# A change to a kernel

A Trainium2 kernel in Tile. Each change is traced through the code before it is run; then its result is given, and at the end why.

## The inputs

From the reference program:

~~~python
D_MODEL = 1024
BATCH = 1
SEQ = 256
DEPTH = 2
N_MIXERS = 2
PLE_DIM = 256
FFN_HIDDEN = ((8 * D_MODEL // 3 + 255) // 256) * 256
DA_HEADS = 8
DA_HEAD_DIM = D_MODEL // (2 * DA_HEADS)
Q_BLOCK = 128
NA_HEADS = 16
NA_HEAD_DIM = D_MODEL // NA_HEADS
GRID_W = 64
NA_KR = 8
NA_KC = 16
NORM_EPS = 1e-6
SUBLN_EPS = 1e-5
N_HEADS = 16
HEAD_DIM = D_MODEL // N_HEADS
HD = N_HEADS * HEAD_DIM
D_FF = ((8 * D_MODEL + 3 * 256 - 1) // (3 * 256)) * 256
BLOCK_Q = 128
N_A = DEPTH // 2
N_B = DEPTH - N_A
EPS = 1e-6
_drawn_inputs = setup_inputs
def setup_inputs(seed=0):
    out = dict(first_inputs(seed))
    for name, value in second_inputs(seed + 1).items():
        if name != "x":
            out[name + "_2"] = value
    return out
def setup_inputs(seed=0):
    import zlib
    import numpy as np
    out = dict(_drawn_inputs(seed))
    spreads = {}
    factors = {'norm_ple': 5.791,
     'da_lambda_k1': 8.0,
     'da_lambda_q2': 8.0,
     'na_b_qkv': 3.836,
     'attn_norm_g_2': 2.789,
     'shared_norm_g_2': 3.397,
     'shared_b_f_2': 5.372,
     'shared_k_norm_g_2': 8.0,
     'fox_q_norm_g_2': 8.0,
     'ple_norm_g_2': 8.0}
    for name, (base, spread) in spreads.items():
        noise = np.random.default_rng([zlib.crc32(name.encode()), seed]).standard_normal(out[name].shape)
        drawn = base * np.exp(spread * noise) if base else spread * noise
        out[name] = __import__('jax').numpy.asarray(drawn.astype(out[name].dtype))
    for name, factor in factors.items():
        out[name] = (out[name] * factor).astype(out[name].dtype)
    return out
~~~

## The kernel

This version passes the check below. Parts that the changes do not touch are left out, as marked.

~~~python
import functools
import math
from contextlib import ExitStack
import concourse.bass as bass
import concourse.tile as tile
from concourse import mybir
from concourse.masks import make_identity
from concourse._compat import with_exitstack
F32 = mybir.dt.float32
F32R = mybir.dt.float32r
AF = mybir.ActivationFunctionType
ALU = mybir.AluOpType
AX = mybir.AxisListType
P = 128
S = 256
D = 1024
# ... lines 17 to 22 stand in the diff
BIG = 3.4e38
NEG = -1e30
LAM_INIT = 0.8 - 0.6 * math.exp(-0.3 * 0)
G_MIX, G_FFN, G_PLE, G_FIN = (0, 8), (16, 24), (32, 40), 48
G_ATT2, G_SH, G_FFN2, G_PLE2 = (56, 64), 72, (80, 88), (96, 104)
# ... lines 28 to 47 stand in the diff
            nc.scalar.activation(hi, src, AF.Identity, bias=bias),
            nc.vector.scalar_tensor_tensor(out=lo, in0=src, scalar=bias, in1=hi.bitcast(F32),
                                           op0=ALU.add, op1=ALU.subtract),
        )
    if scale is not None:
        return (
            nc.scalar.activation(hi, src, AF.Copy, scale=scale),
            nc.vector.scalar_tensor_tensor(out=lo, in0=src, scalar=scale, in1=hi.bitcast(F32),
                                           op0=ALU.mult, op1=ALU.subtract),
        )
    return (
        nc.scalar.activation(hi, src, AF.Copy),
        nc.vector.tensor_tensor(out=lo, in0=src, in1=hi.bitcast(F32), op=ALU.subtract),
    )
class Weights:
# ... lines 63 to 121 stand in the diff
    specs, C = [], {}
    def gain(i, k0):
        if i is None:
            return None
        def g(k):
            t = C["g_l2"] if i == G_L2 else gc[:, i : i + 8]
            return t[:, k0 + k : k0 + k + 1]
        return g
    def add(ap, cols, k0=0, k1=None, g=None):
        k1 = ap.shape[0] if k1 is None else k1
        for k in range(k0, k1, 4 * P):
            e = min(k1, k + 4 * P)
            specs.append(((e - k) // P, cols[1] - cols[0], [ap[k:e, cols[0] : cols[1]]],
                          gain(g, k // P)))
# ... lines 136 to 139 left out
    g512 = lambda i: (i * CG, i * CG + CG)
# ... lines 141 to 151 left out
        for cg in range(2):
            add(down, g512(cg))
        for cg in range(2):
# ... lines 155 to 162 left out
            wo = a["sb_w_o_2"][0] if i == 0 else a["fox_w_o_2"][0]
            gu = a["ffn_w_gu_2"][i]
            add_tail(wo, a["ple_w_proj_2"][i], (gu, 0), (gu, F), a["ffn_w_d_2"][i],
                     a["ple_w_gate_2"][i], G_FFN2[i], G_PLE2[i])
    def add256(ap, c, g):
        specs.append((8, 256, [ap[:, c : c + 256]], gain(g, 0)))
    for l in range(4):
# ... lines 170 to 191 stand in the diff
    h = []
    for t in range(2):
        ht = cst.tile([P, D], F32, tag=f"h{t}", name=f"h{t}")
        nc.scalar.dma_start(out=ht, in_=a["x"][0, t * P : (t + 1) * P, :])
        h.append(ht)
    gc = cst.tile([P, NG], F32, tag="gc", name="gc")
    nc.sync.dma_start(out=gc, in_=a["gains"])
    lrow = bp.tile([P, 4, 64], F32, tag="bias", name="lrow")
    nc.scalar.dma_start(out=lrow.rearrange("p a b -> p (a b)"),
                        in_=a["lam"].to_broadcast([P, 256]))
    W = Weights(nc, raw, whp, wlp, specs)
# ... lines 203 to 205 left out
    def nm(s):
        cnt[0] += 1
        return f"{s}_{cnt[0]}"
# ... lines 209 to 211 left out
    def utile(tag, shape, dt=F32):
        return up.tile(shape, dt, tag=tag, name=nm(tag), bufs=U_BUFS[tag])
    def pair(tag, shape):
        return utile(tag, shape, F32R), utile(tag, shape, F32R)
    def bank(tag):
        return psp.tile([P, 512], F32, tag=tag, name=nm("ps_" + tag), bufs=PS_BUFS[tag])
# ... lines 218 to 222 left out
    stile = lambda shape, dt=F32: st.tile(shape, dt, tag="st", name=nm("st"))
    small = lambda tag, n=1: sm.tile([P, 8], F32, tag=tag, name=nm(tag))[:, 0:n]
    split_out = functools.partial(split, nc)
    last_pow, last_mm = [None], [None]
    def power(v, n=1):
        return nc.gpsimd.tensor_tensor(out=v, in0=v, in1=mhalf[:, 0:n], op=ALU.pow)
    def norm_x(between=None):
        res = []
        bk = banks(["sc", "sc", "tr", "o"])
        for t in range(2):
            hi, lo = pair("x", [P, DC, P])
            for c4 in range(0, DC, 4):
# ... lines 235 to 238 left out
                for c in range(c4, c4 + 4, XP):
                    last = split_out(
# ... lines 241 to 245 left out
        return res
    def rstd_of(t):
        r = rp.tile([P, 2], F32, tag="rs", name=nm("rs"))
        for cg in range(2):
            nc.scalar.activation(junk, h[t][:, cg * CG : (cg + 1) * CG], AF.Square,
                                 accum_out=r[:, cg : cg + 1])
        r0 = r[:, 0:1]
        nc.gpsimd.tensor_tensor(out=r0, in0=r0, in1=r[:, 1:2], op=ALU.add)
        nc.gpsimd.tensor_scalar(r0, r0, 1.0 / D, EPS, op0=ALU.mult, op1=ALU.add)
# ... lines 255 to 267 stand in the diff
        return tuple(y[:, k0 : k0 + n, t * P : (t + 1) * P] for y in x)
    mm3_banks, mm4_banks = banks(["mm"]), banks(["mm", "mm", "mm", "kt"])
    def project(x, n=CG, bk=mm3_banks, by_t=False):
        w = W.take(2)
        res = [next(bk)[:, 0:n] for _ in range(2)]
        order = [(k, t) for k in range(2) for t in range(2)]
# ... lines 274 to 305 stand in the diff
    def constants():
        def const(tag, n, fill):
            c = cst.tile([P, n], F32, tag=tag, name=tag)
            nc.gpsimd.memset(c, fill)
            return c
        def select(ap, n, base, cm, step, fill):
            nc.gpsimd.affine_select(
                out=ap, in_=ap, pattern=[[step, n]], compare_op=ALU.is_ge, fill=fill, base=base,
# ... lines 314 to 330 left out
        ones = const("ones", P, 1.0)
# ... lines 332 to 342 left out
        sub8 = cst.tile([P, 1], F32, tag="sub8", name="sub8")
# ... lines 344 to 352 left out
        gqk8 = cst.tile([P, 1], F32, tag="gqk8", name="gqk8")
# ... lines 354 to 356 left out
        bfrow = cst.tile([P, NH], F32, tag="bfrow", name="bfrow")
# ... lines 358 to 367 left out
        C.update(ndist=ndist, wmask=wmask, smask=smask, cmask=cmask, ones=ones, tri_le=tri_le, nlam=nlam, sub8=sub8, bq8=bq8, gqk8=gqk8, bfrow=bfrow, rep=rep, g_l2=g_l2)
# ... lines 369 to 371 left out
        b = bp.tile([P, 2, 6, 64], F32, tag="bias", name=nm("nb"))
        for r2 in range(2):
# ... lines 374 to 386 left out
    def evac_each(scale, bias=None):
        def f(r, b, c0):
            for c in range(2):
# ... lines 390 to 392 left out
                else:
                    i = bias[1] + c0 + c
                    nc.scalar.activation(r[:, c], src, AF.Identity, scale=scale,
                                         bias=bias[0][:, i : i + 1])
        return f
    etile = lambda: ep.tile([P, 2, S], F32, tag="e", name=nm("e"))
    attile = lambda: atp.tile([P, 2, S], F32, tag="at", name=nm("at"))
    def scores(q, k):
        bs = [bank("sc"), bank("sc")]
        for t in range(2):
            for j in range(2):
                r0 = 64 * j
# ... lines 405 to 408 left out
    def exp_rows(b, bias, e, mn, ss, scale=-1.0):
        nc.vector.tensor_tensor_reduce(out=e, in0=b, in1=bias, scale=scale, scalar=BIG,
                                       op0=ALU.add, op1=ALU.min, accum_out=mn)
        nc.scalar.activation(e, e, AF.Exp, bias=mn, scale=-1.0, accum_out=ss)
    def diff_chunk(hd, q, k, v, oT):
        slope = 2.0 ** (-(hd + 1))
        bs = scores(q, k)
        es = [etile(), etile()]
        mn, ss, rr, cf = small("mn", 4), small("ss", 4), small("rr", 4), small("cf", 2)
        for t in range(2):
            for m in range(2):
# ... lines 420 to 425 stand in the diff
        nc.vector.scalar_tensor_tensor(out=cf, in0=s2[:, :, 0], scalar=C["nlam"], in1=r2[:, :, 1],
                                       op0=ALU.mult, op1=ALU.mult)
        for t in range(2):
            e = es[t]
            nc.vector.scalar_tensor_tensor(out=e[:, 0], in0=e[:, 1], scalar=cf[:, t : t + 1],
                                           in1=e[:, 0], op0=ALU.mult, op1=ALU.add)
        yield
        bt = bank("tr")
        btv = bt.rearrange("p (k q) -> p k q", k=2)
        for t in range(2):
            for c in range(2):
                nc.tensor.transpose(btv[:, c, t * P : (t + 1) * P],
# ... lines 438 to 462 stand in the diff
        bs = scores(q, k)
        mn, ss, rr = small("mn", 4), small("ss", 4), small("rr", 4)
        es = [etile(), etile()]
        for j in range(2):
            for t in range(2):
                i = 2 * j + t
# ... lines 469 to 474 stand in the diff
                i = 2 * j + t
                nc.vector.tensor_scalar(es[j][:, t], es[j][:, t], rr[:, i : i + 1], None,
                                        op0=ALU.mult)
        yield
        bo = bank("o")
        for j in range(2):
            bt = bank("tr")
            btv = bt.rearrange("p (k q) -> p k q", k=2)
            for t in range(2):
                for c in range(2):
                    nc.tensor.transpose(btv[:, c, t * P : (t + 1) * P],
# ... lines 486 to 498 stand in the diff
            b = bank("sc")
            nc.tensor.matmul(b[:, 0:P], qj[:, 0:P], kj[:, 0:P], start=True, stop=True)
            nc.tensor.matmul(b[:, P:384], qj[:, P:S], kj, start=True, stop=True)
            dg = b.rearrange("p (x c) -> p x c", c=S)[:, :, 0:P]
            nc.vector.tensor_tensor(out=dg, in0=dg,
# ... lines 504 to 511 stand in the diff
                nc.vector.tensor_tensor_scan(out=rev, data0=rev,
# ... lines 513 to 519 stand in the diff
            hd = 2 * hp + j
            r0 = 64 * j
            bt = bank("tr")
            for x in range(3):
# ... lines 524 to 540 stand in the diff
                                 s.rearrange("p h d -> p (h d)"), AF.Square)
            r = small("r", nh)
# ... lines 543 to 572 stand in the diff
        for j in range(2):
            b = bank("sc")
            nc.tensor.matmul(b[:, 0:P], q[0:66, j, 0:P], k[0:66, j, 0:P], start=True, stop=True)
            nc.tensor.matmul(b[:, S : 2 * S], q[0:66, j, P:S], k[0:66, j], start=True, stop=True)
            i = 2 * j
            exp_rows(b[:, 0:P], C["cmask"][:, P:S], es[j][:, 0, 0:P], mn[:, i : i + 1],
# ... lines 579 to 584 stand in the diff
            nc.vector.tensor_scalar(e[:, 0, 0:P], e[:, 0, 0:P], rr[:, 2 * j : 2 * j + 1], None,
                                    op0=ALU.mult)
            nc.vector.tensor_scalar(e[:, 1], e[:, 1], rr[:, 2 * j + 1 : 2 * j + 2], None,
                                    op0=ALU.mult)
        yield
        bo = bank("o")
        for j in range(2):
            hd = 2 * hp + j
            e = es[j]
            bt = bank("tr")
            nc.tensor.transpose(bt[:, 0:P], e[:, 0, 0:P], ident)
            nc.tensor.transpose(bt[:, P:S], e[:, 1, 0:P], ident)
# ... lines 597 to 622 stand in the diff
            ps = bank("mm")[:, 0:NH]
            nc.tensor.matmul(ps, C["tri_le"], ls[t], start=True, stop=t == 0)
            if t == 1:
                nc.tensor.matmul(ps, C["ones"], ls[0], start=False, stop=True)
            f = cst.tile([P, NH], F32, tag=f"fc{t}", name=f"fc{t}")
            nc.vector.tensor_copy(f, ps)
            fc.append(f)
        return fc
    def load_p(p_ap):
        pr = pxp.tile([P, 2, S], F32, tag="pr", name=nm("pr"))
        px = pxp.tile([P, 2, 2, S], F32R, tag="px", name=nm("px"))
        keep = tc.keep_in_program_order
        keep(nc.gpsimd.dma_start(out=pr, in_=p_ap.rearrange("(k p) s -> p k s", p=P)))
        keep(nc.scalar.activation(px[:, 0], pr, AF.Copy))
        keep(nc.vector.tensor_tensor(out=px[:, 1], in0=pr, in1=px[:, 0].bitcast(F32),
                                     op=ALU.subtract))
        return px[:, 0], px[:, 1]
    def ple_proj(x):
        w = W.take(1)[0]
        pj = [utile("pj", [P, D]) for _ in range(2)]
# ... lines 643 to 649 stand in the diff
    def add_h(t, cg, src):
        d = h[t][:, cg * CG : (cg + 1) * CG]
        nc.vector.tensor_tensor(out=d, in0=src, in1=d, op=ALU.add)
    def ffn(x, rs, extra):
        aTs = []
        bk = banks(["tr", "sc", "o", "sc"])
        for grp in range(6):
            aT = pair("a" if grp < 4 else "o", [P, 4, S])
# ... lines 658 to 666 left out
            for t in range(2):
# ... lines 668 to 675 left out
                dst = tuple(y[:, 0 : n // P, t * P : (t + 1) * P] for y in aT)
# ... lines 677 to 679 left out
        for cg in range(2):
            ps = [next(mm4_banks), next(mm4_banks)]
# ... lines 682 to 685 left out
            ws = W.take(3)
# ... lines 687 to 691 left out
    def ple(pj, last):
        x = norm_x()
        rs = [rstd_of(t) for t in range(2)]
        for cg in range(2):
            for t, ps in enumerate(project(x, bk=mm4_banks, by_t=True)):
                s = stile([P, CG])
                nc.scalar.activation(s, ps, AF.Sigmoid, scale=rs[t])
                nc.vector.tensor_tensor(out=s, in0=s, in1=pj[t][:, cg * CG : (cg + 1) * CG],
                                        op=ALU.mult)
                add_h(t, cg, s)
# ... lines 702 to 707 stand in the diff
            gf = []
            for cg in range(2):
                gt = bp.tile([P, CG], F32, tag="bias", name=nm("gf"))
                nc.gpsimd.dma_start(out=gt, in_=a["norm_final"][:, cg * CG : (cg + 1) * CG]
                                    .to_broadcast([P, CG]))
                gf.append(gt)
            rs = []
            for t in range(2):
# ... lines 716 to 720 left out
                r2 = rstd_of(t)
                nc.gpsimd.tensor_tensor(out=r2, in0=r2, in1=r1, op=ALU.mult)
                rs.append(r2)
        elif l == 3:
            x = norm_x()
            rs = [rstd_of(t) for t in range(2)]
        elif l == 0:
            order = ExitStack()
            def after(ins):
                for i in ins:
                    order.enter_context(tc.issue_after(i.ins))
            def between(t, last):
                after(last)
                if t == 0:
                    W.fetch()
                    after(W.last)
            with order:
                x = norm_x(between)
                rs = [rstd_of(t) for t in range(2)]
# ... lines 740 to 748 stand in the diff
                ek, chunk = evac_copy(1.0), diff_chunk
            elif l == 1:
                eq = evac_each(scale=0.125, bias=(C["bq8"], 0))
                ek = evac_each(scale=1.0, bias=(gc, G_BNA + 8))
                chunk = na_chunk
# ... lines 754 to 826 stand in the diff
        def extra(grp):
            if l == 0 and grp < 4:
                with tc.issue_after(last_pow[0].ins):
                    na_bias_prepare(2 * grp)
                    na_bias_prepare(2 * grp + 1)
        ffn(x, rs, extra)
# ... lines 833 to 869 left out
~~~

## The check

Each version is built for the chip and then run in the instruction-level simulator with its race detector on. The run must end, and the outputs must be finite and agree with the reference within bounds. A version can fail by a data race, a semaphore race, a deadlock, NaN or inf, wrong values, a read of memory that it has not written, or a refusal by the build. The simulator fills memory that was never written with NaN and refuses most reads of bytes that still belong to an earlier tile. Tile gives a tile its slot at its first write; tiles of one tag take their slots in the order in which the code first writes them, while other ready work may be reordered; a deadlock over slots is found when the kernel is built. The race detector takes semaphore waits and drains, with what follows from them, as order. Queue order serves between TensorE's matmuls and transposes, except in the row-tile case below; on another engine it does not order a compute instruction's write after an earlier compute instruction's read, whatever the distance. It also counts as data races, when nothing orders them, two engines on one PSUM bank and 32-partition quadrant, reads included; two matmuls from different row tiles of one tiling mode into one bank and quadrant; and two Pool instructions in which different Q7 cores both read or both write the same 16 partitions, the cores being counted from each operand's start partition. A wait on an engine's compute instruction covers its earlier compute instructions. Most reads of SBUF or PSUM bytes last written under another tensor's name are refused, padding included.

## Change 1, to the kernel above

~~~diff
--- before.py
+++ after.py
@@ -17,6 +17,7 @@
 F = 2816
 DC = D // P
 CG = 512
+LEAD = 8
 NH = 16
 EPS = 1e-6
 SUBLN_EPS = 1e-5
@@ -28,20 +29,24 @@
 G_SUB, G_BNA = 112, 113
 NG = G_BNA + 24
 G_L2 = -1
-class Pipeline:
-    def __init__(self, n):
-        self.n, self.open = n, []
-    def _finish(self):
-        for _ in self.open.pop(0):
-            pass
-    def add(self, gen):
-        next(gen)
-        self.open.append(gen)
-        if len(self.open) == self.n:
-            self._finish()
-    def end(self):
-        while self.open:
-            self._finish()
+class Flow:
+    def __init__(self, W):
+        self.at, self.todo, self.W = 0, [], W
+    def put(self, place, fn):
+        self.todo.append((place, len(self.todo), fn))
+    def later(self, groups, fn):
+        self.put(self.at + groups, fn)
+    def due(self, end=math.inf):
+        while self.todo and min(self.todo)[0] <= end:
+            first = min(self.todo)
+            self.todo.remove(first)
+            first[2]()
+    def run(self, gen):
+        for slots in gen:
+            self.at += 1
+            self.W.used += slots
+            self.W.fill(LEAD)
+            self.due(self.at)
 def split(nc, hi, lo, src, scale=None, bias=None):
     if bias is not None:
         return (
@@ -63,59 +68,68 @@
     def __init__(self, nc, raw, wh, wl, specs):
         self.nc, self.raw, self.wh, self.wl = nc, raw, wh, wl
         self.specs = specs
-        self.ready, self.i, self.n = [], 0, 0
+        self.ready, self.taken = [], 0
+        self.made = self.used = 0
+        self.pieces = self._pieces()
+    def _pieces(self):
+        nc = self.nc
+        for i, (nk, ncol, parts, gain) in enumerate(self.specs):
+            size, w = nk * ncol, min(ncol, CG)
+            t = self.raw.tile([P, 2048], F32, tag="raw", name=f"raw{i}")
+            tv = t[:, 0:size].rearrange("p (k n) -> p k n", k=nk)
+            c0 = 0
+            for ap in parts:
+                n = ap.shape[1]
+                step = nk if i else nk // 4
+                for k in range(0, nk, step):
+                    nc.sync.dma_start(
+                        out=tv[:, k : k + step, c0 : c0 + n],
+                        in_=ap[k * P : (k + step) * P, :].rearrange("(k p) n -> p k n", p=P),
+                    )
+                c0 += n
+            got, first = [], self.made
+            for a in range(0, size, w):
+                c = a % CG if w == 256 else 0
+                if c == 0:
+                    hi = self.wh.tile([P, CG], F32R, tag="wh", name=f"wh{i}_{a}")
+                    lo = self.wl.tile([P, CG], F32R, tag="wl", name=f"wl{i}_{a}")
+                got.append((hi[:, c : c + w], lo[:, c : c + w]))
+                self.last = split(nc, *got[-1], t[:, a : a + w], scale=gain and gain(a // ncol))
+                if c + w > 256:
+                    self.made += 1
+                    if a + w < size:
+                        yield
+            self.ready.append((got, first))
+            yield
+    def fill(self, n):
+        while self.made < self.used + n and next(self.pieces, self) is not self:
+            pass
     def fetch(self):
-        nc = self.nc
-        nk, ncol, parts, gain = self.specs[self.n]
-        i = self.n
-        self.n += 1
-        size = nk * ncol
-        t = self.raw.tile([P, 2048], F32, tag="raw", name=f"raw{i}")
-        hi = self.wh.tile([P, 2048], F32R, tag="wh", name=f"wh{i}")
-        lo = self.wl.tile([P, 2048], F32R, tag="wl", name=f"wl{i}")
-        tv = t[:, 0:size].rearrange("p (k n) -> p k n", k=nk)
-        c0 = 0
-        for ap in parts:
-            w = ap.shape[1]
-            step = nk if i else nk // 4
-            for k in range(0, nk, step):
-                nc.sync.dma_start(
-                    out=tv[:, k : k + step, c0 : c0 + w],
-                    in_=ap[k * P : (k + step) * P, :].rearrange("(k p) n -> p k n", p=P),
-                )
-            c0 += w
-        step = ncol if gain else 512
-        for a in range(0, size, step):
-            b = min(size, a + step)
-            w, h, l = t[:, a:b], hi[:, a:b], lo[:, a:b]
-            g = gain(a // ncol) if gain else None
-            self.last = split(nc, h, l, w, scale=g)
-        self.ready.append(
-            tuple(x[:, 0:size].rearrange("p (k n) -> p k n", k=nk) for x in (hi, lo))
-        )
-    def prefetch(self, n):
-        while self.n < len(self.specs) and self.n < self.i + n:
-            self.fetch()
+        n = len(self.ready)
+        while len(self.ready) == n:
+            next(self.pieces)
     def take(self, n=1):
-        self.prefetch(n)
-        got = self.ready[self.i : self.i + n]
-        self.ready[self.i : self.i + n] = [None] * n
-        self.i += n
-        return got
+        while len(self.ready) < self.taken + n:
+            next(self.pieces)
+        got = self.ready[self.taken : self.taken + n]
+        self.ready[self.taken : self.taken + n] = [None] * n
+        self.taken += n
+        self.used = max(self.used, got[0][1])
+        return [y[0] for y in got]
 @with_exitstack
 def two_blocks_kernel(ctx: ExitStack, tc: tile.TileContext, a: dict, out: bass.AP):
     nc = tc.nc
     PS = bass.MemoryType.PSUM
     pool = lambda name, bufs, **kw: ctx.enter_context(tc.tile_pool(name=name, bufs=bufs, **kw))
     cst = pool("cst", 1)
-    raw, whp, wlp = pool("raw", 3), pool("wh", 3), pool("wl", 3)
+    raw, whp, wlp = pool("raw", 2), pool("wh", 12), pool("wl", 12)
     up = pool("u", 4)
     pxp = pool("px", 1)
     st = pool("st", 5)
-    ep = pool("e", 4)
-    atp = pool("at", 2)
-    bp = pool("bias", 2)
-    sm = pool("sm", 3)
+    ep = pool("e", 6)
+    atp = pool("at", 4)
+    bp = pool("bias", 4)
+    sm = pool("sm", 6)
     rp = pool("rp", 4)
     drp = pool("drp", 1, space=bass.MemoryType.DRAM)
     psp = pool("psp", 1, space=PS)
@@ -170,22 +184,23 @@
         if l < 3:
             w = (a["da_w_qkv"], a["na_w_qkv"], a["sb_w_qkv_2"])[l][0]
             gm = (G_MIX[0], G_MIX[1], G_L2)[l]
-            for g in (0, 2, 4, 5):
+            for g in (0, 2, 4):
                 add(w, g512(g), g=gm)
             for c in (512, 768):
                 add256(w, c, gm)
                 add256(w, D + c, gm)
+                add256(w, 2 * D + c, gm)
         else:
             w, wq = a["shared_w_kvf_2"], a["fox_w_q_2"][0]
             gq = G_ATT2[1]
             add(w, g512(0), g=G_SH)
             add(w, (D + 768, 2 * D + NH), g=G_SH)
+            add(wq, g512(0), g=gq)
             add(w, g512(2), g=G_SH)
-            add(wq, g512(0), g=gq)
-            add256(w, D + 512, G_SH)
             for c in (512, 768):
                 add256(w, c, G_SH)
                 add256(wq, c, gq)
+            add256(w, D + 512, G_SH)
         tail_specs(l)
     ident = cst.tile([P, P], F32, tag="ident", name="ident")
     make_identity(nc, ident)
@@ -255,13 +270,11 @@
         last_pow[0] = power(r0)
         return r0
     def mm3(ps, x, w, first, last):
-        n = w[0].shape[1]
-        for k in range(n):
+        for k, (wh, wl) in enumerate(w):
             xh, xl = x[0][:, k], x[1][:, k]
-            nc.tensor.matmul(ps, xh, w[1][:, k], start=first and k == 0, stop=False)
-            nc.tensor.matmul(ps, xh, w[0][:, k], start=False, stop=False)
-            last_mm[0] = nc.tensor.matmul(ps, xl, w[0][:, k], start=False,
-                                          stop=last and k == n - 1)
+            nc.tensor.matmul(ps, xh, wl, start=first and k == 0, stop=False)
+            nc.tensor.matmul(ps, xh, wh, start=False, stop=False)
+            last_mm[0] = nc.tensor.matmul(ps, xl, wh, start=False, stop=last and k == len(w) - 1)
     def chunks(x, k0, n, t=None):
         if t is None:
             return tuple(y[:, k0 : k0 + n] for y in x)
@@ -274,32 +287,43 @@
         for k, t in sorted(order, key=lambda y: y[::-1]) if by_t else order:
             mm3(res[t], chunks(x[t], 4 * k, 4), w[k], k == 0, k == 1)
         return res
-    def project256(x):
-        w = W.take(1)[0]
-        res = []
-        for t in range(2):
-            ps = bank("mm")[:, 0:256]
-            mm3(ps, x[t], w, True, True)
-            res.append(ps)
-        return res
-    def project_n(x, n, by_t=False):
-        return project(x, by_t=by_t) if n == 4 else project256(x)
+    def groups(x, n, done, by_t=False, nk=2):
+        w = W.take(1 if n == 256 else 2)
+        nk = 2 if n == CG else 4
+        res = [bank("mm")[:, 0:n] for _ in range(2)]
+        order = [(k, t) for k in range(0, DC, 8 // len(w)) for t in range(2)]
+        if by_t or len(w) == 1:
+            order.sort(key=lambda y: y[::-1])
+        for k0, t in order:
+            wk = w[k0 // 4 if len(w) == 2 else 0]
+            for k in range(0, 8 // len(w), nk):
+                mm3(res[t], chunks(x[t], k0 + k, nk), wk[k : k + nk],
+                    k0 + k == 0, k0 + k + nk == DC)
+                if k0 + k + nk == DC:
+                    done(t, res[t])
+                yield 2 if n > 256 and n < CG else 1
     def keep_v(x, rs, v, c0, n=CG):
-        for t, ps in enumerate(project(x) if n == CG else project256(x)):
+        def done(t, ps):
             nc.scalar.activation(v[t][:, c0 : c0 + n], ps, AF.Copy, scale=rs[t])
-    def keep_t(x, rs, r, c0, n, evac, by_t=False):
+        return groups(x, n, done)
+    def keep_t(flow, x, rs, r, c0, n, evac, by_t=False):
         stg = []
-        for t, ps in enumerate(project_n(x, n, by_t)):
-            s = stile([P, CG])
-            nc.scalar.activation(s[:, 0 : n * P], ps, AF.Copy, scale=rs[t])
-            stg.append(s)
-        for c2 in range(0, n, 2):
+        def turn(c2):
             b = bank("kt")
             for c in range(2):
                 for t in range(2):
                     nc.tensor.transpose(b[:, (2 * c + t) * P : (2 * c + t + 1) * P],
                                         stg[t][:, (c2 + c) * P : (c2 + c + 1) * P], ident)
             evac(r[:, c2 : c2 + 2], b, c0 + c2)
+        def done(t, ps):
+            s = stile([P, CG])
+            nc.scalar.activation(s[:, 0 : n * P], ps, AF.Copy, scale=rs[t])
+            stg.append(s)
+            if t == 1:
+                for c2 in range(0, n, 2):
+                    flow.later(TURN + c2, functools.partial(turn, c2))
+        return groups(x, n * P, done, by_t)
+    TURN = 2
     AH = 2
     RC = 31
     junk = cst.tile([P, CG], F32, tag="junk", name="junk")
@@ -420,6 +444,7 @@
                 i = 2 * t + m
                 exp_rows(bs[m][:, t * S : (t + 1) * S], C["ndist"][t], es[t][:, m], mn[:, i : i + 1],
                          ss[:, i : i + 1], scale=-slope)
+        yield
         nc.vector.reciprocal(rr, ss)
         r2 = rr.rearrange("p (t m) -> p t m", m=2)
         s2 = ss.rearrange("p (t m) -> p t m", m=2)
@@ -438,25 +463,31 @@
                                     es[t][:, 0, c * P : (c + 1) * P], ident)
         aT = attile()
         nc.scalar.activation(aT.rearrange("p k q -> p (k q)"), bt, AF.Copy)
+        yield
         bo = bank("o")
+        on = st.tile([P, 2, P], F32, tag="on", name=nm("on"), bufs=2)
         f = small("f", 2)
         for t in range(2):
             o = bo[:, t * P : (t + 1) * P]
             for c in range(2):
                 nc.tensor.matmul(o, aT[:, c, t * P : (t + 1) * P], v[c][:, hd * P : (hd + 1) * P],
                                  start=c == 0, stop=c == 1)
-            nc.scalar.activation(junk[:, 0:P], o, AF.Square, scale=rr[:, 2 * t : 2 * t + 1],
-                                 accum_out=f[:, t : t + 1])
-        r0 = r2[:, :, 0]
+        for t in range(2):
+            nc.scalar.activation(on[:, t], bo[:, t * P : (t + 1) * P], AF.Copy,
+                                 scale=rr[:, 2 * t : 2 * t + 1])
+            nc.vector.tensor_tensor_reduce(out=junk[:, 0:P], in0=on[:, t], in1=on[:, t], scale=1.0,
+                                           scalar=0.0, op0=ALU.mult, op1=ALU.add,
+                                           accum_out=f[:, t : t + 1])
         nc.gpsimd.tensor_scalar(f, f, 1.0 / P, SUBLN_EPS, op0=ALU.mult, op1=ALU.add)
         power(f, 2)
-        nc.gpsimd.tensor_tensor(out=f, in0=f, in1=r0, op=ALU.mult)
-        on = st.tile([P, 2, P], F32, tag="on", name=nm("on"), bufs=2)
-        nc.vector.tensor_tensor(out=on, in0=bo[:, 0:S].rearrange("p (t d) -> p t d", t=2),
-                                in1=f.unsqueeze(2).to_broadcast([P, 2, P]), op=ALU.mult)
-        for t in range(2):
-            nc.tensor.transpose(bo[:, S + t * P : S + (t + 1) * P], on[:, t], ident)
-        split_out(oT[0], oT[1], bo[:, S : 2 * S], scale=C["sub8"])
+        yield
+        nc.vector.tensor_tensor(out=on, in0=on, in1=f.unsqueeze(2).to_broadcast([P, 2, P]),
+                                op=ALU.mult)
+        yield
+        bt = bank("tr")
+        for t in range(2):
+            nc.tensor.transpose(bt[:, t * P : (t + 1) * P], on[:, t], ident)
+        split_out(oT[0], oT[1], bt[:, 0:S], scale=C["sub8"])
     def na_chunk(hp, q, k, v, oT):
         bias = bp.tile([P, 2, 384], F32, tag="bias", name=nm("nb"))
         nc.gpsimd.dma_start(out=bias.rearrange("p j e -> p (j e)"), in_=nb_dram[hp])
@@ -469,6 +500,7 @@
                 o0 = (2 - 2 * t) * 64
                 exp_rows(bs[j][:, t * S : (t + 1) * S], bias[:, j, o0 : o0 + S], es[j][:, t],
                          mn[:, i : i + 1], ss[:, i : i + 1])
+        yield
         nc.vector.reciprocal(rr, ss)
         for j in range(2):
             for t in range(2):
@@ -486,13 +518,14 @@
                                         es[j][:, t, c * P : (c + 1) * P], ident)
             aT = attile()
             nc.scalar.activation(aT.rearrange("p k q -> p (k q)"), bt, AF.Copy)
+            yield
             hd = 2 * hp + j
             for c in range(2):
                 nc.tensor.matmul(bo[64 * j : 64 * j + 64, 0:S], v[c][:, hd * 64 : (hd + 1) * 64],
                                  aT[:, c], start=c == 0, stop=c == 1)
         split_out(oT[0], oT[1], bo[:, 0:S], bias=gc[:, G_BNA + 16 + hp : G_BNA + 17 + hp])
     def stick_chunk(hp, q, k, v, oT):
-        ws = []
+        ws, cs, bs = [], [], []
         for j in range(2):
             r0 = 64 * j
             qj, kj = q[r0 : r0 + 64], k[r0 : r0 + 64]
@@ -504,8 +537,12 @@
                                     in1=C["smask"].unsqueeze(1).to_broadcast([P, 2, P]), op=ALU.add)
             w = etile().rearrange("p a b -> p (a b)")[:, 0:384]
             c = etile().rearrange("p a b -> p (a b)")[:, 0:384]
+            nc.scalar.activation(c, b[:, 0:384], AF.Sigmoid, scale=-1.0)
             nc.scalar.activation(w, b[:, 0:384], AF.Sigmoid)
-            nc.scalar.activation(c, b[:, 0:384], AF.Sigmoid, scale=-1.0)
+            ws.append(w)
+            cs.append(c)
+        yield
+        for w, c in zip(ws, cs):
             for x0, n in ((0, P), (P, S)):
                 rev = bass.AP(tensor=c.tensor, offset=c.offset + x0 + n - 1,
                               ap=[list(c.ap[0]), [-1, n]])
@@ -513,7 +550,6 @@
                                              data1=C["ones"][:, 0:1].to_broadcast([P, n]),
                                              initial=1.0, op0=ALU.mult, op1=ALU.min)
             nc.vector.tensor_tensor(out=w[:, 0:383], in0=w[:, 0:383], in1=c[:, 1:384], op=ALU.mult)
-            ws.append(w)
         yield
         bo = bank("o")
         for j in range(2):
@@ -524,17 +560,44 @@
                 nc.tensor.transpose(bt[:, x * P : (x + 1) * P], ws[j][:, x * P : (x + 1) * P], ident)
             av = attile().rearrange("p k q -> p (k q)")[:, 0:384]
             nc.scalar.activation(av, bt[:, 0:384], AF.Copy)
+            yield
             o = bo[r0 : r0 + 64]
             nc.tensor.matmul(o[:, 0:S], v[0][:, hd * 64 : (hd + 1) * 64], av[:, 0:S],
                              start=True, stop=False)
             nc.tensor.matmul(o[:, P:S], v[1][:, hd * 64 : (hd + 1) * 64], av[:, S:384],
                              start=False, stop=True)
         split_out(oT[0], oT[1], bo[:, 0:S])
-    def fox_keep(pss, rs, fc, c0, n, is_q):
-        res = [utile("a", [P, 4, S]) for _ in range(n // 2)]
+    def fox_keep(flow, x, rs, fc, res, c0, n, is_q, turn_after, by_t=False):
         nh, h0 = 2 * n, 2 * c0
         gas = []
-        for t, ps in enumerate(pss):
+        def turn(h2):
+            g = slice(h2, h2 + 4)
+            for t in range(2):
+                f = fc[t][:, h0 + h2 : h0 + h2 + 4].unsqueeze(2)
+                one = C["ones"][:, 0:4].unsqueeze(2)
+                if is_q:
+                    nc.gpsimd.tensor_copy(gas[t][:, g, 64:65], f)
+                    nc.gpsimd.tensor_copy(gas[t][:, g, 65:66], one)
+                else:
+                    nc.gpsimd.tensor_copy(gas[t][:, g, 64:65], one)
+                    nc.gpsimd.tensor_scalar(gas[t][:, g, 65:66], f, -1.0, None, op0=ALU.mult)
+            for h in (h2, h2 + 2):
+                b = bank("kt")
+                for j in range(2):
+                    for t in range(2):
+                        nc.tensor.transpose(b[0:66, (2 * j + t) * P : (2 * j + t + 1) * P],
+                                            gas[t][:, h + j], ident)
+                dst = res[h // 4][0:66, h % 4 : h % 4 + 2].rearrange("p h s -> p (h s)")
+                if is_q:
+                    nc.scalar.activation(dst, b[0:66], AF.Copy, scale=C["gqk8"][0:66])
+                else:
+                    nc.vector.tensor_copy(dst, b[0:66])
+        def normed(s, r):
+            ga = bp.tile([P, 8, 66], F32, tag="bias", name=nm("ga"))[:, 0:nh]
+            nc.vector.tensor_tensor(out=ga[:, :, 0:64], in0=s,
+                                    in1=r.unsqueeze(2).to_broadcast([P, nh, 64]), op=ALU.mult)
+            gas.append(ga)
+        def done(t, ps):
             s, sq = stile([P, 8, 64])[:, 0:nh], stile([P, 8, 64])[:, 0:nh]
             nc.scalar.activation(s.rearrange("p h d -> p (h d)"), ps, AF.Copy, scale=rs[t])
             nc.scalar.activation(sq.rearrange("p h d -> p (h d)"),
@@ -543,30 +606,11 @@
             nc.vector.tensor_reduce(out=r, in_=sq, axis=AX.X, op=ALU.add)
             nc.gpsimd.tensor_scalar(r, r, 1.0 / 64, EPS, op0=ALU.mult, op1=ALU.add)
             power(r, nh)
-            ga = bp.tile([P, 8, 66], F32, tag="bias", name=nm("ga"))[:, 0:nh]
-            nc.vector.tensor_tensor(out=ga[:, :, 0:64], in0=s,
-                                    in1=r.unsqueeze(2).to_broadcast([P, nh, 64]), op=ALU.mult)
-            f = fc[t][:, h0 : h0 + nh].unsqueeze(2)
-            one = C["ones"][:, 0:nh].unsqueeze(2)
-            if is_q:
-                nc.gpsimd.tensor_copy(ga[:, :, 64:65], f)
-                nc.gpsimd.tensor_copy(ga[:, :, 65:66], one)
-            else:
-                nc.gpsimd.tensor_copy(ga[:, :, 64:65], one)
-                nc.gpsimd.tensor_scalar(ga[:, :, 65:66], f, -1.0, None, op0=ALU.mult)
-            gas.append(ga)
-        for h2 in range(0, nh, 2):
-            b = bank("kt")
-            for j in range(2):
-                for t in range(2):
-                    nc.tensor.transpose(b[0:66, (2 * j + t) * P : (2 * j + t + 1) * P],
-                                        gas[t][:, h2 + j], ident)
-            dst = res[h2 // 4][0:66, h2 % 4 : h2 % 4 + 2].rearrange("p h s -> p (h s)")
-            if is_q:
-                nc.scalar.activation(dst, b[0:66], AF.Copy, scale=C["gqk8"][0:66])
-            else:
-                nc.vector.tensor_copy(dst, b[0:66])
-        return res
+            flow.later(2, lambda: normed(s, r))
+            if t == 1:
+                for h2 in range(0, nh, 4):
+                    flow.later(turn_after + h2 // 2, functools.partial(turn, h2))
+        return groups(x, n * P, done, by_t)
     def fox_chunk(hp, q, k, v, oT):
         es = [etile(), etile()]
         mn, ss, rr = small("mn", 4), small("ss", 4), small("rr", 4)
@@ -579,6 +623,7 @@
                      ss[:, i : i + 1])
             exp_rows(b[:, S : 2 * S], C["cmask"], es[j][:, 1], mn[:, i + 1 : i + 2],
                      ss[:, i + 1 : i + 2])
+        yield
         nc.vector.reciprocal(rr, ss)
         for j in range(2):
             e = es[j]
@@ -597,26 +642,24 @@
             nc.tensor.transpose(bt[:, S:384], e[:, 1, P:S], ident)
             av = attile().rearrange("p k q -> p (k q)")[:, 0:384]
             nc.scalar.activation(av, bt[:, 0:384], AF.Copy)
+            yield
             o = bo[64 * j : 64 * j + 64]
             nc.tensor.matmul(o[:, 0:S], v[0][:, hd * 64 : (hd + 1) * 64], av[:, 0:S],
                              start=True, stop=False)
             nc.tensor.matmul(o[:, P:S], v[1][:, hd * 64 : (hd + 1) * 64], av[:, S:384],
                              start=False, stop=True)
         split_out(oT[0], oT[1], bo[:, 0:S])
-    def log_sigmoid(pss, rs):
-        ls = []
-        for t, ps in enumerate(pss):
-            f = cst.tile([P, NH], F32, tag=f"f{t}", name=f"f{t}")
-            nc.vector.scalar_tensor_tensor(out=f, in0=ps, scalar=rs[t], in1=C["bfrow"], op0=ALU.mult,
-                                           op1=ALU.add)
-            l = cst.tile([P, NH], F32, tag=f"l{t}", name=f"l{t}")
-            nc.scalar.activation(l, f, AF.Abs)
-            nc.scalar.activation(l, l, AF.Exp, scale=-1.0)
-            nc.scalar.activation(l, l, AF.Ln, bias=1.0)
-            nc.vector.scalar_tensor_tensor(out=l, in0=f, scalar=0.0, in1=l, op0=ALU.min,
-                                           op1=ALU.subtract)
-            ls.append(l)
-        return ls
+    def log_sigmoid(t, ps, rs):
+        f = cst.tile([P, NH], F32, tag=f"f{t}", name=f"f{t}")
+        nc.vector.scalar_tensor_tensor(out=f, in0=ps, scalar=rs[t], in1=C["bfrow"], op0=ALU.mult,
+                                       op1=ALU.add)
+        l = cst.tile([P, NH], F32, tag=f"l{t}", name=f"l{t}")
+        nc.scalar.activation(l, f, AF.Abs)
+        nc.scalar.activation(l, l, AF.Exp, scale=-1.0)
+        nc.scalar.activation(l, l, AF.Ln, bias=1.0)
+        nc.vector.scalar_tensor_tensor(out=l, in0=f, scalar=0.0, in1=l, op0=ALU.min,
+                                       op1=ALU.subtract)
+        return l
     def cumsum(ls):
         fc = []
         for t in range(2):
@@ -643,7 +686,7 @@
         for t in range(2):
             for cg in range(2):
                 ps = next(mm4_banks)
-                mm3(ps, chunks(x, 0, 2, t), tuple(y[:, :, cg * CG : (cg + 1) * CG] for y in w),
+                mm3(ps, chunks(x, 0, 2, t), w[cg::2],
                     True, True)
                 nc.scalar.activation(pj[t][:, cg * CG : (cg + 1) * CG], ps, AF.Copy)
         return pj
@@ -702,6 +745,12 @@
                 if last:
                     nc.sync.dma_start(out=out[0, t * P : (t + 1) * P, cg * CG : (cg + 1) * CG],
                                       in_=h[t][:, cg * CG : (cg + 1) * CG])
+    PLACES = [
+        [(s, s + 2, s + 4, s + 6, s + 8, s + 9) for s in (20, 24.2, 28.4, 32.6, 36.8, 41, 47, 50)],
+        [(s, s + 2, s + 4, s + 6, s + 8) for s in (20, 24.2, 28.4, 32.6, 36.8, 41, 47, 50)],
+        [(s, s + 2, s + 4, s + 6, s + 8) for s in (20, 24.2, 28.4, 32.6, 36.8, 41, 47, 50)],
+        [(s, s + 2, s + 4, s + 6, s + 8) for s in (26, 29.6, 33.2, 36.8, 41.5, 45, 49.5, 52)],
+    ]
     for l in range(4):
         if l == 2:
             x = norm_x()
@@ -740,9 +789,28 @@
         else:
             x = norm_x()
             rs = [rstd_of(t) for t in range(2)]
-        o2 = lambda: pair("o", [P, 4, S])
-        cut = lambda y, c: tuple(z[:, c] for z in y)
+        oTs = [pair("o", [P, 4, S]) for _ in range(2)]
+        cut = lambda c: tuple(z[:, c % 4] for z in oTs[c // 4])
         p_ap = a["pT"][l] if l < 2 else a["pT_2"][l - 2]
+        flow = Flow(W)
+        v = [utile("a", [P, D]) for _ in range(2)]
+        b4 = []
+        def wo_first():
+            b4.extend(next(mm4_banks) for _ in range(4))
+            for cg in range(2):
+                w = W.take(1)[0]
+                for t in range(2):
+                    for k in (0, 2):
+                        mm3(b4[2 * cg + t], chunks(oTs[0], k, 2, t),
+                            w[k : k + 2], k == 0, False)
+                        yield 1
+            ws.extend(W.take(2))
+            for cg in range(2):
+                for t in range(2):
+                    mm3(b4[2 * cg + t], chunks(oTs[1], 0, 2, t),
+                        ws[cg][0:2], False, False)
+                    yield 0
+        ws = []
         if l < 3:
             if l == 0:
                 eq = evac_each(scale=lambda c: 0.125 * 2.0 ** (c + 1))
@@ -754,73 +822,57 @@
             else:
                 eq, ek, chunk = evac_copy(0.125), evac_copy(1.0), stick_chunk
             q, k = utile("a", [P, 4, S]), utile("a", [P, 4, S])
-            keep_t(x, rs, q, 0, 4, eq, True)
-            keep_t(x, rs, k, 0, 4, ek)
-            if l == 0:
+            qk = [utile("a", [P, 4, S]) for _ in range(2)]
+            qs = [q[:, c] for c in range(4)] + [y[:, c] for y in qk for c in range(2)]
+            ks = [k[:, c] for c in range(4)] + [y[:, 2 + c] for y in qk for c in range(2)]
+            work = [keep_t(flow, x, rs, q, 0, 4, eq, True), keep_t(flow, x, rs, k, 0, 4, ek),
+                    keep_v(x, rs, v, 0)]
+            for c0 in (4, 6):
+                y = qk[c0 // 2 - 2]
+                work += [keep_t(flow, x, rs, y[:, 0:2], c0, 2, eq),
+                         keep_t(flow, x, rs, y[:, 2:4], c0, 2, ek),
+                         keep_v(x, rs, v, P * c0, 256)]
+            work.append(wo_first())
+            places = PLACES[l]
+        else:
+            chunk = fox_chunk
+            tc.keep_in_program_order(
+                nc.scalar.preload_act_table_set("natural_log_exp_and_others"))
+            ls, fc = [], []
+            def values_gates(t, ps):
+                nc.scalar.activation(v[t][:, 768:1024], ps[:, 0:256], AF.Copy, scale=rs[t])
+                ls.append(log_sigmoid(t, ps[:, 256 : 256 + NH], rs))
+                if t == 1:
+                    flow.later(5, lambda: fc.extend(cumsum(ls)))
+            q, k = ([utile("a", [P, 4, S]) for _ in range(2)] for _ in range(2))
+            qs, ks = ([y[c // 2][:, 2 * (c % 2) : 2 * (c % 2) + 2] for c in range(4)] for y in (q, k))
+            keep = lambda *y: fox_keep(flow, x, rs, fc, *y)
+            work = [keep(k, 0, 4, False, 10, True), groups(x, 256 + NH, values_gates),
+                    keep(q, 0, 4, True, 4), keep_v(x, rs, v, 0)]
+            for c0 in (4, 6):
+                y = [[utile("a", [P, 4, S])] for _ in range(2)]
+                for z, u in zip((ks, qs), y):
+                    z += [u[0][:, 0:2], u[0][:, 2:4]]
+                work += [keep(y[0], c0, 2, False, 4), keep(y[1], c0, 2, True, 4)]
+            work += [keep_v(x, rs, v, CG, 256), wo_first()]
+            places = PLACES[l]
+        for c in range(8):
+            gen = chunk(c, qs[c], ks[c], v, cut(c))
+            for n in places[c]:
+                flow.put(n, functools.partial(next, gen, None))
+        px = []
+        flow.put(24, lambda: px.extend(load_p(p_ap)))
+        for i, y in enumerate(work):
+            flow.run(y)
+            if l == 0 and i == 1:
                 with tc.issue_after(last_pow[0].ins):
                     constants()
-            v = [utile("a", [P, D]) for _ in range(2)]
-            W.prefetch(AH)
-            oTs = [o2(), o2()]
-            run = Pipeline(2)
-            for c in range(4):
-                run.add(chunk(c, q[:, c], k[:, c], v, cut(oTs[0], c)))
-                if c == 0:
-                    keep_v(x, rs, v, 0)
-            keep_v(x, rs, v, CG)
-            px = load_p(p_ap)
-            for c0 in (4, 6):
-                qk = utile("a", [P, 4, S])
-                keep_t(x, rs, qk[:, 0:2], c0, 2, eq)
-                keep_t(x, rs, qk[:, 2:4], c0, 2, ek)
-                W.prefetch(AH)
-                for c in range(2):
-                    run.add(chunk(c0 + c, qk[:, c], qk[:, 2 + c], v, cut(oTs[1], c0 - 4 + c)))
-            run.end()
-        else:
-            tc.keep_in_program_order(
-                nc.scalar.preload_act_table_set("natural_log_exp_and_others"))
-            kp = project(x, by_t=True)
-            v = [utile("a", [P, D]) for _ in range(2)]
-            fp = project(x, 256 + NH)
-            for t in range(2):
-                nc.scalar.activation(v[t][:, 768:1024], fp[t][:, 0:256], AF.Copy, scale=rs[t])
-            ls = log_sigmoid([y[:, 256 : 256 + NH] for y in fp], rs)
-            keep_v(x, rs, v, 0)
-            with tc.issue_after(last_mm[0].ins):
-                fc = cumsum(ls)
-            k = fox_keep(kp, rs, fc, 0, 4, False)
-            q = fox_keep(project(x), rs, fc, 0, 4, True)
-            keep_v(x, rs, v, CG, 256)
-            px = load_p(p_ap)
-            oTs = [o2(), o2()]
-            run = Pipeline(2)
-            W.prefetch(AH)
-            two = lambda y, c: y[c // 2][:, 2 * (c % 2) : 2 * (c % 2) + 2]
-            for c in range(4):
-                run.add(fox_chunk(c, two(q, c), two(k, c), v, cut(oTs[0], c)))
-            for c0 in (4, 6):
-                k = fox_keep(project256(x), rs, fc, c0, 2, False)
-                q = fox_keep(project256(x), rs, fc, c0, 2, True)
-                W.prefetch(AH)
-                for c in range(2):
-                    run.add(fox_chunk(c0 + c, two(q, c), two(k, c), v, cut(oTs[1], c0 - 4 + c)))
-            run.end()
-        b4 = [next(mm4_banks) for _ in range(4)]
-        acc = [[b4[0], b4[2]], [b4[1], b4[3]]]
-        for cg in range(2):
-            w = W.take(1)[0]
-            for t in range(2):
-                mm3(acc[t][cg], chunks(oTs[0], 0, 4, t), w, True, False)
-        ws = W.take(2)
-        part = lambda w, c: tuple(y[:, c : c + 2] for y in w)
-        for cg in range(2):
-            for t in range(2):
-                mm3(acc[t][cg], chunks(oTs[1], 0, 2, t), part(ws[cg], 0), False, False)
+        flow.due()
         for t in range(2):
             for cg in range(2):
-                mm3(acc[t][cg], chunks(oTs[1], 2, 2, t), part(ws[cg], 2), False, True)
-                add_h(t, cg, acc[t][cg])
+                ps = b4[2 * cg + t]
+                mm3(ps, chunks(oTs[1], 2, 2, t), ws[cg][2:4], False, True)
+                add_h(t, cg, ps)
         x = norm_x()
         rs = [rstd_of(t) for t in range(2)]
         pj = ple_proj(px)
~~~

### Trace

1. Hunks in order.
- `LEAD = 8`.
- `Pipeline` becomes `Flow`, a list of (place, index, function).
- `Weights` becomes a piece generator. Tiles `wh`/`wl` are [P,512] with 12 slots each, and `raw` has 2.
- Pools `e` 6, `at` 4, `bias` 4, `sm` 6.
- Spec order is changed for the qkv weights.
- `mm3` takes a list of (hi, lo) pairs. `groups`, `keep_v` and `keep_t` become generators.
- The four chunk functions gain yields. `diff_chunk` moves its norm to `on` and to a second `tr` bank.
- `fox_keep`, `log_sigmoid` and `ple_proj` are adapted. `PLACES`, `wo_first` and the layer body are rewritten.

2. Weight pieces. A (4,512) spec has size 2048 and w=512, so a=0,512,1024,1536: four tiles, index a//ncol=0..3 for the gain. A (8,256) spec has c=0,256 alternating; `if c == 0` makes a new tile and `if c + w > 256` counts it, so four tiles hold eight pairs. The 272-wide spec has c=0 and four tiles. The PLE spec (2,1024) gives pieces k0c0,k0c1,k1c0,k1c1, and `w[cg::2]` picks k0 and k1 of one half. Indices are right.

3. Does take order match spec order? For l<3 the specs are q, k, v at 512 columns, then q, k, v at 256 for c=512 and 768. `work` is the same. For l=3: k, the 272 block, q, v, then (k,q) twice, then `D + 512`; `work` ends with `keep_v(x, rs, v, CG, 256)`. They agree. Later takes follow `add_tail`, whose lines are left out; `wo_first` and the end still take 1, 1, 2 as the removed lines did.

4. Steps of `groups`. n=512: two specs, nk=2, k0 in 0,4, t in 0,1: 8 yields. n=256: one spec, nk=4: 4 yields. n=272: 4 yields of 2 slots. The last test `k0 + k + nk == DC` holds once per t, so each t gets one start, one stop and one `done`.

5. Can `fill` write over pieces still to be read, or wait for a reader that comes later? After step j of a group starting at piece B, the last piece made is at most B+j+7, which needs the slot of B+j-5. For q with by_t, step 5 reads pieces 0,1 the second time, step 6 reads 2,3. j=5 needs piece 0, j=6 piece 1, j=7 piece 2, j=8 piece 3: all emitted. Without by_t, pieces 0..3 are finished by step 4. The 272 group at step 3 has used 6, needing piece B+1, read at step 2. In `wo_first`, j=8 needs B+3, read by step 4. The two kept `ws` are eight pieces, and the PLE take adds four: 12. The FFN's `W.take(3)` asks for at most twelve pieces. Every release precedes its reuse in the code.

6. Timeline for l<3: q 1–8, k 9–16, v 17–24, q4 25–28, k4 29–32, v4 33–36, q6 37–40, k6 41–44, v6 45–48, `wo_first` 49–60. `done` for t=1 runs with `at` one below the group's end, so turns fall at 9,11; 17,19; 29; 33; 41; 45. Chunks 0–3 start at 20 or later, after 19. Chunk 4 starts at 37, after 33; chunk 6 at 47, after 45. v columns 0:512 are written by 24 and first read at 26; v6 is written during step 48 and read at 53. `wo_first` starts with `at`=48; diff chunk 3 ended at 42. Its last four steps read `oTs[1]` chunks 4,5, and chunk 5 ends at 50. Chunks 6,7 are flushed by `flow.due()`.

7. Timeline for l=3: k 1–8, gates 9–12, q 13–20, v 21–28, k4 –32, q4 –36, k6 –40, q6 –44, v –48. `cumsum` is due at 16, and k turns at 17, so `fc` is filled. `normed` for q t=1 runs at 21, turns at 23 and 25; chunk 0 starts at 26. q4 turns at 39 and chunk 4 starts at 42; q6 turns at 47, chunk 6 at 50. The tight place is chunk 4 with heads 8,9, columns 512:640 of v: its matmul is due at 47.5, so at 48. The t=1 `done` of the last `keep_v` runs while `at` is 47. The write comes before the read.

8. Do the yield counts match? `diff_chunk` now has 5 yields, so six calls and six places. The other three have 4 yields and five places. `next(gen, None)` absorbs the end.

9. Could `min(self.todo)` compare functions? The index is `len(self.todo)`, which is reused after removals, so two entries with equal place and index would raise. l=0: turn at 41 gets index 24 against chunk 5's 30; at 45, 18 against 32; at 29, 42 against 5. l=1,2: 19 against 25; 14 against 27. l=3: place 19 has 43 and 42; 35 has 37 and 35; 39 has 32 and 29; 43 has 26 and 24; 45 has 20 against 25; 47 has 21 against 26. No tie.

10. Slots over time. `stick_chunk` needs four `e` tiles: at 50, chunk 6 still holds two w (its c tiles ended at 49), plus four is six of six. Chunk 5's last w is read at 47. At place 19, fox holds k's two `ga` and q's first: three of four `bias`. `on` lives 3 steps with starts at least 3 apart, in two slots. `st` stays at five or fewer.

11. PSUM. `bo` of tag `o` spans s+6 to s+8, and the next chunk's s+6 is at least 3 later. `tr` is filled and emptied in one segment. `b4` holds mm and kt banks from 48 on, and the last `kt` turn is at 47. In `diff_chunk`, t=1's start clears bits of the `o` bank, but t=0 is already complete and the data stays, as the Trainium skill's PSUM page says. `PS_BUFS` is left out.

12. Arithmetic. Before: mean of (o·rr)², then f·rr·o. Now `on` = o·rr, `f` from its squares, then on·f, transposed and scaled by `sub8`. Equal. `tensor_tensor_reduce` reads two SBUF operands of one start partition, as VectorE may. `junk`, written by two engines, is ordered by the framework.

13. Names at first use. `constants()` runs after work item 1, at 16, before chunk 0 at 20. `ws` and `px` exist before they are run; `px` is filled at 24. Each ga row read by a transpose has its columns 0:64, 64 and 65 written first.

14. Space. `wh` and `wl` keep 12·2048 = 3·8192 bytes. `raw` gives back 8192; `e` and `at` add 4096 each, `bias` 2·3072, `sm` about 576: a growth near 6.7 KB. The total cannot be formed, as `U_BUFS` and the constants are left out.

15. Weighing: no fault appears in the printed lines. The riskiest new access is chunk 4's read of v in layer 3 at 48, closed by `nc.scalar.activation(v[t][:, c0 : c0 + n], ps, AF.Copy, scale=rs[t])` emitted at 47. What remains is the unseen space total. The version is expected to pass.

Verdict before the run: it passes the check (chance of passing: 82 in 100).

### Result

The version passed the check.

## Why change 1 passed

A near version read memory that it had not written, or went out of bounds:

~~~text
RuntimeError: Attempt to read data for sbuf tensor a_15_182 (id: 32) accessed memory that's uninitialized
~~~

From that version to this one (the hunks that bear on the fault; 5 others are left out):

~~~diff
--- before.py
+++ after.py
@@ -191,5 +190,5 @@
                 add256(w, c, gm)
                 add256(w, D + c, gm)
-            add(w, g512(5), g=gm)
+                add256(w, 2 * D + c, gm)
         else:
             w, wq = a["shared_w_kvf_2"], a["fox_w_q_2"][0]
@@ -848,6 +831,7 @@
                 y = qk[c0 // 2 - 2]
                 work += [keep_t(flow, x, rs, y[:, 0:2], c0, 2, eq),
-                         keep_t(flow, x, rs, y[:, 2:4], c0, 2, ek)]
-            work += [keep_v(x, rs, v, CG), wo_first()]
+                         keep_t(flow, x, rs, y[:, 2:4], c0, 2, ek),
+                         keep_v(x, rs, v, P * c0, 256)]
+            work.append(wo_first())
             places = PLACES[l]
         else:
~~~

The easiest place to break is the order in which the attention chunks read `v` and the projections write it. In layers 0 to 2, chunk 4 starts from place 36.8. Its first matmul on `v` columns from 512 (in `diff_chunk`, `v[c][:, hd * P : (hd + 1) * P]`) is due at 42.8, so it is written at 43.

Here `keep_v(x, rs, v, P * c0, 256)` follows q4 and k4. It takes steps 33–36 and fills columns 512:768 of both `v` tiles by step 36. The second one fills 768:1024 by step 48, before chunk 6 reads them at 53.

The near version put one `keep_v(x, rs, v, CG)` after q6 and k6. That is steps 41–48, with the copies to `v[0]` and `v[1]` traced in steps 46 and 48. No printed hunk moves chunk 4's place; at that place its read at 43 was traced before any write of those columns. No dependency could make it wait.

The message names an `a` tile, which is `v`'s tag; likely `v[0]` in layer 0. The rule comes from the check and the message: most reads of bytes never written are refused.

On a chip. No chip run of this version is shown, and a pass in the simulator leaves that open.

The trace in hindsight. The forecast was right. Step 6 built the timeline that decides it, listing v4 at 33–36, but compared reads only for columns 0:512 and for v6; chunk 4's read at 43 was not set against v4. Step 7 did make that comparison for layer 3 (read at 48, written just before), and step 15 named it.

Step 6 is false in "Chunks 6,7 are flushed by `flow.due()`": in layer 0 their last places are 56 and 59, in layers 1 and 2 they are 55 and 58, and `wo_first` runs to 60, so both finish inside `flow.run`. Step 11 is false in "at least 3 later" for layer 3: chunks 6 and 7 start at 49.5 and 52, only 2.5 apart; chunk 6's last place, 57.5, still comes before chunk 7's s+6 at 58.

Step 5's FFN claim, step 11's bank counts and step 14's total rested on left-out lines; the pass settles them for the build and simulator.

To carry over. When a kernel's work is rescheduled by place numbers, set each consumer's traced place against the step that traces the write of exactly the columns it reads, per layer and per column half. A read traced before its write has nothing to wait for.
